# A change to a kernel

A Trainium2 kernel in raw Bass. Each change is traced through the code before it is run; then its result is given, and at the end why.

## The inputs

From the reference program:

~~~python
D_MODEL = 1024
BATCH = 1
SEQ = 256
DEPTH = 2
HEAD_DIM = 64
NSA_HEADS = 8
NSA_KV_HEADS = 2
NSA_GROUP = NSA_HEADS // NSA_KV_HEADS
MOBA_HEADS = 8
MIX_WIDTH = (NSA_HEADS + MOBA_HEADS) * HEAD_DIM
ROT_DIM = HEAD_DIM // 4
ROPE_THETA = 500000.0
CMP_LEN = 32
CMP_STRIDE = 16
CMP_HIDDEN = 256
SLC_BLOCK = 64
SLC_TOPN = 16
WINDOW = 512
MOBA_BLOCK = 256
MOBA_TOPK = 3
Q_BLOCK = 128
SLC_CHUNK = 128
MOBA_CHUNK = 32
D_FF = 2816
EPS = 1e-6
NEG = -1e30
FORCE_BONUS = 1e4
NSA_Q_COLS = NSA_HEADS * HEAD_DIM
NSA_KV_COLS = 3 * 2 * NSA_KV_HEADS * HEAD_DIM
NSA_GATE_COLS = NSA_HEADS * 3
MOBA_COLS = 3 * MOBA_HEADS * HEAD_DIM
IN_COLS = NSA_Q_COLS + NSA_KV_COLS + NSA_GATE_COLS + MOBA_COLS
RW_HEADS = 8
RW_HEAD_DIM = 64
RW_WIDTH = RW_HEADS * RW_HEAD_DIM
RW_DECAY_RANK = 64
RW_ICLR_RANK = 64
RW_GATE_RANK = 128
RW_COLS = 3 * RW_WIDTH + RW_DECAY_RANK + RW_ICLR_RANK + RW_GATE_RANK
RW_GN_EPS = 64e-5
RET_HEADS = 4
RET_QK_DIM = 64
RET_V_DIM = 128
RET_CHUNK = 128
def setup_inputs(seed=0):
    out = dict(first_inputs(seed))
    for name, value in second_inputs(seed + 1).items():
        if name != "x":
            out[name + "_2"] = value
    return out
def setup_inputs(seed=0):
    import zlib
    import numpy as np
    out = dict(_drawn_inputs(seed))
    spreads = {}
    factors = {'norm_ffn1': 3.579,
     'norm_mix': 4.318,
     'pos_ck': 8.0,
     'norm_ffn2': 4.128,
     'rw_w_up_2': 8.0,
     'rw_a0_2': 6.018,
     'rw_k_k_2': 4.867,
     'rw_k_a_2': 4.236,
     'rw_lnx_g_2': 5.402,
     'rw_lnx_b_2': 8.0,
     'sg_ln_g_2': 6.443,
     'sg_ln_b_2': 23.897,
     'ffn_conv_b_2': 4.942,
     'sg_b_2': 3.03}
    for name, (base, spread) in spreads.items():
        noise = np.random.default_rng([zlib.crc32(name.encode()), seed]).standard_normal(out[name].shape)
        drawn = base * np.exp(spread * noise) if base else spread * noise
        out[name] = __import__('jax').numpy.asarray(drawn.astype(out[name].dtype))
    for name, factor in factors.items():
        out[name] = (out[name] * factor).astype(out[name].dtype)
    return out
~~~

## The kernel

This version passes the check below. Parts that the changes do not touch are left out, as marked.

~~~python
from collections import Counter
from contextlib import ExitStack
import concourse.bass as bass
import numpy as np
from concourse import mybir
F32 = mybir.dt.float32
ALU = mybir.AluOpType
ACT = mybir.ActivationFunctionType
AX = mybir.AxisListType.X
P = 128
D = 1024
KT = D // P
S = 256
NT = S // P
DEPTH = 2
D_FF = 2816
# ... lines 17 to 32 left out
FF_W = 2 * P
N_CHUNK = D_FF // FF_W
# ... lines 35 to 57 left out
    at, place = 0, {}
# ... lines 59 to 81 left out
def norm_scalar(act, c, ph, t, before=None, between=None):
    s, n0 = ph.s, ph.n0
    for half in range(2):
        n, cols = 2 * t + half, slice(half * D // 2, (half + 1) * D // 2)
        if before:
            before.x_ready(act, t, half)
# ... lines 88 to 137 left out
def turned_high_scalar(act, c, banks, ph, high, of=BLOCKS):
# ... lines 139 to 142 left out
def turned_low_vector(dve, c, banks, ph, high, low, of=BLOCKS):
# ... lines 144 to 147 left out
NORM_COUNTS = dict(sumsq_ready=4, sum_ready=2, root_ready=2, rstd_ready=2, h_ready=4, turned=4, hT_high=4, hT_ready=4)
class Phase:
    prev = nxt = start = final = tables = None
# ... lines 151 to 172 left out
class FfnMemory:
    def __init__(self, at, name, place):
        part = KT * FF_W
        def block(kind, col):
            return at(f"{name}_{kind}_{col}", col, [P, part], F32R if "split" in kind else F32)[:]
        self.hT = at(f"{name}_hT_split", place["hT"], [P, 2, KT, S], F32R)
        self.act = at(f"{name}_act_split", place["act"], [P, 2, 2, 2, S], F32R)
        self.arrived = [[block(f"arrived_gate_up{slot}", col) for col in cols] for slot, cols in enumerate(place["arrived"])]
        self.arrived_down = block("arrived_down", place["arrived_down"])
        self.parts = [[[block(f"split_gate_up{slot}", col) for col in cols] for cols in place["parts"][slot]] for slot in range(2)]
        self.down_parts = [[block("split_down", col) for col in cols] for cols in place["down_parts"]]
        if "taps" in place:
            self.taps = at(f"{name}_taps", place["taps"], [P, 2, CONV_W])
def blocks(first, *shape):
    width = KT * FF_W
    if not shape:
        return first
    step = width * int(np.prod(shape[1:]))
    return [blocks(first + n * step, *shape[1:]) for n in range(shape[0])]
def ffn_phase(nc, c, phase, mem, gain, weights, factor=0.5, conv=None, turn_banks=FIRST_BANKS, row_banks=(4, 5), same_as=None):
    ph = Phase(nc, phase, "gain_loaded gate0 gate1 up0 up1 down gate_high gu_high gu_split "
                          "down_high down_split hidden_ready silu_ready product_ready act_high act_ready down_done "
# ... lines 195 to 197 left out
    hT_parts, act_parts = mem.hT, mem.act
# ... lines 199 to 202 left out
    hT = (hT_parts[:, 0], hT_parts[:, 1])
# ... lines 204 to 211 left out
    LOOPS = (N_CHUNK - LOOP0) // 2
    LAST = N_CHUNK - 1
    assert LOOP0 + 2 * LOOPS == N_CHUNK
    def tap(slot, which, f, j):
        at = (which * 2 + f) * 4 + j
        return taps[:, slot, at:at + 1]
    def arrived(part, slot):
        return mem.arrived_down if part == 2 else mem.arrived[slot][part]
    def flat(a):
        return a.rearrange("p k n -> p (k n)")
    def load_gate(sp):
        if ph.prev:
            ph.prev.free_first(sp)
        sp.dma_start(arrived(0, 0), weights[0:P, :]).then_inc(s["gate0"], 16)
    def sync(sp):
        def load_gu(i, slot, reuse):
            if reuse:
                sp.wait_ge(s["gu_split"], n0["gu_split"] + i * 2 - 2)
            for part in range(2):
                sp.dma_start(arrived(part, slot), weights[bass.ds(i * (3 * P) + part * P, P), :]
                             ).then_inc(s[gu_loaded[part][slot]], 16)
        def load_down(i, slot, reuse):
            if reuse:
                sp.wait_ge(s["down_split"], n0["down_split"] + i)
            sp.dma_start(arrived(2, slot), weights[bass.ds(i * (3 * P) + 2 * P, P), :]).then_inc(s["down"], 16)
# ... lines 237 to 249 left out
        sp.dma_start(arrived(1, 0), weights[P:2 * P, :]).then_inc(s["up0"], 16)
# ... lines 251 to 273 left out
    def scalar(act):
        def high_part(i, slot, n_loads, reuse, part):
# ... lines 276 to 278 left out
            act.activation(flat(w[part][slot][0]), arrived(part, slot), ACT.Copy).then_inc(s["gu_high"], 1)
# ... lines 280 to 282 left out
        def high_down(i, slot, reuse):
# ... lines 284 to 286 left out
            act.activation(flat(w[2][slot][0]), arrived(2, slot), ACT.Copy).then_inc(s["down_high"], 1)
        def high_first(part, h):
            act.wait_ge(s[gu_loaded[part][0]], n0[gu_loaded[part][0]] + 16)
            ks = slice(4 * h, 4 * h + 4)
            value = arrived(part, 0).rearrange("p (k n) -> p k n", k=KT)[:, ks]
# ... lines 292 to 295 left out
        def turned_high(of=BLOCKS):
            turned_high_scalar(act, c, turn_banks, ph, hT[0], of)
# ... lines 298 to 356 left out
        last_load = 16 * (N_CHUNK // 2)
# ... lines 358 to 367 left out
    def low_part(dve, i, slot, part):
        dve.wait_ge(s["gu_high"], n0["gu_high"] + i * 2 + part - 1)
        high, low = w[part][slot]
        dve.tensor_tensor(flat(low), arrived(part, slot), plain(flat(high)), ALU.subtract).then_inc(s["gu_split"], 1)
    def low_up(dve, q):
# ... lines 373 to 375 left out
        value = arrived(1, 0).rearrange("p (k n) -> p k n", k=KT)[:, ks]
        dve.tensor_tensor(low[:, ks], value, plain(high[:, ks]), ALU.subtract).then_inc(s["gu_split" if q == 3 else "up_split"], 1)
    def turned_low(dve, of):
        turned_low_vector(dve, c, turn_banks, ph, hT[0], hT[1], of)
    def low_gate(dve, h):
# ... lines 381 to 383 left out
        value = arrived(0, 0).rearrange("p (k n) -> p k n", k=KT)[:, ks]
        dve.tensor_tensor(low[:, ks], value, plain(high[:, ks]), ALU.subtract).then_inc(s["gu_split" if h else "gate_low"], 1)
# ... lines 386 to 398 left out
    def vector(dve):
# ... lines 400 to 402 left out
        def low_down(i, slot):
            dve.wait_ge(s["down_high"], n0["down_high"] + i + 1)
            high, low = w[2][slot]
            dve.tensor_tensor(flat(low), arrived(2, slot), plain(flat(high)), ALU.subtract).then_inc(s["down_split"], 1)
# ... lines 407 to 481 left out
    def tensor(pe):
        def rows(t, part, ks):
            toks = slice(t * P, (t + 1) * P)
            high, low = w[part][0]
            for k in ks:
                if part == 0 and k % 4 == 0:
                    pe.wait_ge(s["hT_ready"], n0["hT_ready"] + 2 * t + k // 4 + 1)
                last = matmul3(pe, c.ps[row_banks[t]][:, part * S:(part + 1) * S], (hT[0][:, k, toks], hT[1][:, k, toks]),
# ... lines 490 to 500 left out
        def hidden_by_rows():
            pe.wait_ge(s["gate_low"], n0["gate_low"] + 1)
            rows(0, 0, range(0, 4))
            pe.wait_ge(s["gu_split"], n0["gu_split"] + 1)
# ... lines 505 to 509 left out
            pe.wait_ge(s["gu_split"], n0["gu_split"] + 2)
# ... lines 511 to 520 left out
        def hidden(i, slot, after_first=None):
            for f in range(2):
                bank = c.ps[2 * slot + f]
                for part in range(2):
                    if after_first and f == 0 and part == 1:
                        after_first()
                    pe.wait_ge(s["gu_split"], n0["gu_split"] + i * 2 + part + 1)
                    high, low = w[part][slot]
                    for k in range(KT):
                        last = matmul3(pe, bank[:, part * S:(part + 1) * S],
                                       (high[:, k, f * P:(f + 1) * P], low[:, k, f * P:(f + 1) * P]),
                                       (hT[0][:, k, :], hT[1][:, k, :]), k == 0, k == KT - 1)
# ... lines 533 to 537 left out
        def down(i, slot, first=False):
            pe.wait_ge(s["down_split"], n0["down_split"] + i + 1)
# ... lines 540 to 553 left out
            hidden(i * 2 + LOOP0 + 1, 0)
            down(i * 2 + LOOP0, 1)
        hidden(LAST - 1, 1)
        down(LAST - 2, 0)
        hidden(LAST, 0)
        pe.wait_ge(s["down_split"], n0["down_split"] + LAST)
        pe.wait_ge(s["act_ready"], n0["act_ready"] + 2 * LAST)
        for t in range(NT if conv is not None else 1):
            for half in range(2):
                for f in range(2):
                    down_bank(1, f, t, half, False, False)
        pe.wait_ge(s["down_split"], n0["down_split"] + N_CHUNK)
        pe.wait_ge(s["act_ready"], n0["act_ready"] + 2 * N_CHUNK)
        for half in range(2):
            down_bank(0, 0, 0, half, False, False)
            down_bank(0, 1, 0, half, False, True).then_inc(s["bank_done"], 1)
        for half in range(2):
            if half and ph.nxt:
                ph.nxt.turn_first(pe)
            for f in range(2 if conv is None else 0):
                down_bank(1, f, 1, half, False, False)
            if half and ph.nxt:
                ph.nxt.turn_early(pe)
            down_bank(0, 0, 1, half, False, False)
            down_bank(0, 1, 1, half, False, True).then_inc(s["bank_done"], 1)
    def free_gain(sp):
        sp.wait_ge(s["h_ready"], n0["h_ready"] + 2 * NT)
    def free_first(sp):
        sp.wait_ge(s["gu_split"], n0["gu_split"] + 2 * N_CHUNK)
    def free_down(sp):
        sp.wait_ge(s["down_split"], n0["down_split"] + N_CHUNK)
    def free_parts(act):
        act.wait_ge(s["hidden_ready"], n0["hidden_ready"] + 2 * N_CHUNK)
    even, odd = 16 * (N_CHUNK - N_CHUNK // 2), 16 * (N_CHUNK // 2)
    ph.counts = Counter(gain_loaded=16, gate0=even, up0=even, gate1=odd, up1=odd, down=16 * N_CHUNK, gu_split=2 * N_CHUNK, gu_high=2 * N_CHUNK - 2,
                        gate_high=2, gate_low=1, up_high=2, up_split=3, rows_ready=2, rows_copied=2,
                        down_high=N_CHUNK, down_split=N_CHUNK, down_done=N_CHUNK - 2, bank_done=2 * NT, residual_done=2 * NT,
                        **{name: 2 * N_CHUNK for name in "hidden_ready silu_ready product_ready act_high act_ready".split()},
                        **NORM_COUNTS)
    ph.free_gain, ph.free_first, ph.free_second, ph.free_down, ph.free_parts = free_gain, free_first, free_first, free_down, free_parts
    ph.sync, ph.scalar, ph.vector, ph.tensor = sync, scalar, vector, tensor
    ph.vector_split, ph.vector_norm = vector_split, vector_norm
    ph.turn_early, ph.vector_between, ph.load_gate = turn_early, vector_between, load_gate
    return ph
RING = 3
UNIT = KT * 2 * P
class Ring:
    def __init__(self, ph, used, use_counts, arrived, parts):
        self.arrived, self.parts = arrived, parts
        self.s, self.n0, self.used, self.use_counts = ph.s, ph.n0, used, use_counts
    def load(self, sp, n, src):
        if n >= RING:
            sp.wait_ge(self.s["unit_split"], self.n0["unit_split"] + n - RING + 1)
        width = src.shape[1]
        sp.dma_start(self.arrived[n % RING][:, 0:width], src).then_inc(self.s[f"unit{n % RING}"], 16)
    def high(self, eng, n, width=UNIT, part=None):
        eng.wait_ge(self.s[f"unit{n % RING}"], self.n0[f"unit{n % RING}"] + 16 * (n // RING + 1))
        if n >= RING:
            eng.wait_ge(self.s[self.used], self.n0[self.used] + self.use_counts[n - RING])
        cols = slice(0, width) if part is None else slice(part * width // 4, (part + 1) * width // 4)
        eng.activation(self.parts[n % RING][0][:, cols], self.arrived[n % RING][:, cols], ACT.Copy
                       ).then_inc(self.s["unit_high"], 4 if part is None else 1)
    def low(self, eng, n, width=UNIT, part=None):
        slot = n % RING
        cols = slice(0, width) if part is None else slice(part * width // 4, (part + 1) * width // 4)
        eng.wait_ge(self.s["unit_high"], self.n0["unit_high"] + 4 * n + (4 if part is None else part + 1))
        last = eng.tensor_tensor(self.parts[slot][1][:, cols], self.arrived[slot][:, cols],
                                 plain(self.parts[slot][0][:, cols]), ALU.subtract)
        if part in (None, 3):
            last.then_inc(self.s["unit_split"], 1)
    def operand(self, n, first, width):
        return tuple(self.parts[n % RING][lo][:, first:first + width] for lo in range(2))
RING_NAMES = " unit0 unit1 unit2 unit_high unit_split"
def both(parts, *index):
    return tuple(parts[(slice(None), lo, *index)] for lo in range(2))
FIRST_BASE = 45568
N_JOBS = 20
JOBS_FIRST = 10
N_WORK = 3 * NT * 4 * NH + 3 * NT * P + NT * NH
W_UNIT = KT * (2 * P + GATE_COLS)
# ... lines 634 to 640 stand in the diff
    c.attention = at("attention", 4128, [P, 10 * S + N_WORK])
    c.branch_rows = at("branch_rows", 4128 + 10 * S + N_WORK, [P, 3, Q_COLS])
    c.wc2 = at("w_cmp2", 12320, [P, 2, 2, 2, DH])
    c.pos = at("pos", 43632 + W_UNIT, [P, 2, CJ])
    c.raw = at("raw", 12832, [P, N_TURNED, S])
    c.rot = at("rot", 17440, [P, N_ROT, S])
    c.vtok = at("v_tokens", 21024, [P, NT, 2 * P + Q_COLS])
    c.gates = at("gates", 22560, [P, NT, GATE_COLS])
    c.kc = at("k_cmp", 22608, [P, GROUPS, 16])
    c.vc = at("v_cmp_by_head", 22640, [P, NH, DH])
    widths = (UNIT, W_UNIT, UNIT)
    c.units_arrived = [at(f"mixer_arrived{n}", col, [P, w]) for n, (col, w) in enumerate(zip((23152, 43632, 25200), widths))]
    c.units_parts = [[at(f"mixer_parts{n}_{lo}", col + lo * w, [P, w], F32R)[:] for lo in range(2)] for n, (col, w) in enumerate(zip((27248, 35440, 31344), widths))]
    c.roots = at("roots", 40064, [P, S])[:]
    c.cos_rooted = at("cos_rooted", 40320, [P, S])[:]
    c.sin_rooted = at("sin_rooted", 40576, [P, S])[:]
    c.score_scale = at("score_scale", 40832, [P, NT])[:]
    c.spread = c.h[:, 1, 0:NT * P].rearrange("p (t n) -> p t n", t=NT)
    c.cos_part = c.work[:, 0:2 * S].rearrange("p (a n) -> p a n", a=2)
    c.kcols = c.h[:].rearrange("p t d -> p (t d)")[:, 0:2 * GROUPS * CJ * N_CMP].rearrange(
        "p (v j g n) -> p v j g n", v=2, g=GROUPS, j=CJ)
    hid_w = 2 * 2 * GROUPS * 16
    c.hid = c.work[:, 2 * S:2 * S + hid_w].rearrange("p (v f g n) -> p v f g n", v=2, f=2, g=GROUPS)
    c.hid_rows = c.work[:, D - P:D]
    c.hid_v = c.work[:, 2 * S + hid_w:2 * S + hid_w + 2 * NH * 16].rearrange("p (f g r n) -> p f g r n", f=2, g=GROUPS, r=REP)
Q_T, KS_T, KW_T, MQ_T, MK_T = 0, 4, 5, 6, 10
N_ROT = 14
CMP_T = N_ROT
N_TURNED = N_ROT + 4
W_IN = 2 * P + 4 * P + 2 * P + 2 * P + GATE_COLS + 3 * Q_COLS
WI_UNITS = [(n * 2 * P, 2 * P) for n in range(4)] + [(8 * P, 2 * P + GATE_COLS)]
WI_UNITS += [(10 * P + GATE_COLS + n * 2 * P, 2 * P) for n in range(6)]
def w_in_columns():
    def head(first, n):
        return list(range(first + n * DH, first + (n + 1) * DH))
    def kv(which):
        return Q_COLS + which * GROUPS * DH
    order = []
    for which in (0, 1):
        for g in range(GROUPS):
            order += head(kv(which), g)
    for j in range(REP):
        order += head(0, j) + head(0, REP + j)
    for which in (2, 4, 3, 5):
        order += head(kv(which), 0) + head(kv(which), 1)
    order += range(kv(6), IN_COLS)
    assert len(order) == W_IN
    return order
def attention_units():
    units = []
    for t in range(NT):
        units += [(t, b, r + g * REP) for b in (1, 2) for r in range(REP) for g in range(GROUPS)]
    return units + [(t, 3, h) for t in range(NT) for h in range(NH)]
NSA_COUNTS = dict(gain_loaded=16, unit0=80, unit1=80, unit2=80, pos_loaded=32, wc1_loaded=32, wc2_loaded=64,
                  hid_turned=1, hid_copied=1, pad_ready=2, unit_high=60, copied=20, gelu_ready=1, exp_ready=48, pT_ready=48, cmp_exp=1,
                  oT_high=4, unit_split=15, kcols_ready=1, sin_done=14, rotated=14, repeated=1, masked=48,
                  kv_copied=2, cmp_masked=1, cmp_max_ready=1, cmp_shifted=1, cmp_kept=1, cmp_sum_ready=1,
                  norm_step=25, cmp_pT_ready=1, branch_read=6, nsa_done=2, oT_ready=4, nsa_added=2, moba_done=2,
                  residual_done=4, projected=21, swapped=14, hid_ready=1, scored=48, kv_ready=1, p_turned=48,
                  cmp_scored=4, added=48, cmp_turned=1, cmp_summed=2, o_turned=4, nsa_out=2, out_ready=4,
                  roots_turned=1, scaled=2,
                  **{**NORM_COUNTS, "sum_ready": 1, "root_ready": 1, "rstd_ready": 2})
def nsa_phase(nc, c, gain, w_in, pos, w_c1, w_c2, w_out, same_as=None):
    ph = Phase(nc, "nsa",
                                "gain_loaded pos_loaded wc1_loaded wc2_loaded projected copied swapped sin_done rotated "
                                "kcols_ready pad_ready hid_ready gelu_ready repeated kv_ready kv_copied cmp_scored cmp_masked "
                                "cmp_max_ready cmp_shifted cmp_exp cmp_kept cmp_sum_ready cmp_turned cmp_pT_ready cmp_summed "
                                "hid_turned hid_copied scored masked exp_ready p_turned pT_ready added norm_step branch_read nsa_done moba_done o_turned "
                                "roots_turned scaled oT_high oT_ready nsa_out nsa_added out_ready residual_done" + NORM_NAMES + RING_NAMES, same_as)
    s, n0 = ph.s, ph.n0
    jobs = [(0, v * P, "both_ways", CMP_T + 2 * v) for v in range(2)]
    jobs += [(1 + j // 2, j % 2 * P, "rotate", Q_T + j) for j in range(4)]
    jobs += [(3, 0, "rotate", KS_T), (3, P, "rotate", KW_T), (4, 0, "tokens", 0), (4, 0, "tokens", 1)]
    jobs += [(5 + j // 2, j % 2 * P, "rotate", MQ_T + j) for j in range(8)]
    jobs += [(9 + half, 0, "values", 1 + half) for half in range(2)]
    N_IN = len(WI_UNITS)
    N_UNITS = N_IN + KT // 2
    assert len(jobs) == N_JOBS
    last_job = [max(i for i, job in enumerate(jobs) if job[0] == u) for u in range(N_IN)]
    ring = Ring(ph, "projected", [last + 1 for last in last_job] + [N_JOBS + 1], c.units_arrived, c.units_parts)
    rotated_jobs = [i for i, j in enumerate(jobs) if j[2] == "rotate"]
    at = 0
    def scratch(n):
        nonlocal at
        at += n
        return c.attention[:, at - n:at]
    units = attention_units()
    N_ATT = len(units)
    LAG = 3
    scores = [scratch(S) for _ in range(3)]
    BATCH = 4
    N_PLACES = 6
    probs = [scratch(S) for _ in range(4)] + [c.raw[:, n, :] for n in (KS_T, KW_T)]
    probsT = [scratch(S) for _ in range(3)] + [c.raw[:, CMP_T + n, :] for n in range(3)]
    low = scratch(NT * 4 * NH)
    total = scratch(NT * 4 * NH)
    weight = scratch(NT * 4 * NH)
    cs, cp, cpT = scratch(NT * P), scratch(NT * P), scratch(NT * P)
    c_low = scratch(NT * NH)
    parts = [c.branch_rows[:, b] for b in range(3)]
    o = c.h
    hid_bank = kv_bank = c.ps[4]
    ROOT_BANK = c.ps[5]
    KV_K, KV_V, CMP_S = 128, 192, 256
    NSA_T = 2 * NH
    MOBA = NT * NSA_T
    def n_done(t, b):
        return t * NSA_T + b * NH if b < 3 else MOBA + (t + 1) * NH
    def column(t, b, h):
        return (t * 4 + b) * NH + h
    def operands(t, b, h):
        if b == 3:
            rows = slice((h % 2) * DH, (h % 2 + 1) * DH)
            return rows, MQ_T + h // 2, MK_T + h // 2, 2 * P + h * DH
        g = h // REP
        return slice(g * DH, (g + 1) * DH), Q_T + h % REP, (KS_T, KW_T)[b - 1], (b - 1) * P + g * DH
    def job_bank(i):
        return c.ps[i % 4 if i < JOBS_FIRST else 0]
    def sum_bank(t, b):
        return c.ps[4 + b] if b < 3 else c.ps[4 + t]
    def score_place(u):
        return c.ps[1 + u % 2 * 2][:, 0:(units[u][0] + 1) * P]
    def turned_place(u):
        return c.ps[7][:, u % 2 * S:u % 2 * S + (units[u][0] + 1) * P]
    def out_bank(t, k, half):
        return c.ps[(4, 1)[half] if t == 0 and k >= 4 else (0, 2)[half]]
    def o_bank(n):
        return c.ps[(2, 6, 6, 6)[n]]
    def o_part(n):
        return n % 2, slice(n // 2 * 4, n // 2 * 4 + 4)
    N_PIECES = 24
    def job_of_piece(p):
        return (JOBS_FIRST + p // 2, p % 2 == 1) if p < 16 else (N_JOBS - 2 + (p - 16) // 4, p % 4 == 3)
    def width(n):
        return KT * WI_UNITS[n][1] if n < N_IN else 2 * D
    PIECE_AT = {u: p for p, u in enumerate(u for u in range(MOBA) if u % 4 != 3)}
    ENDS_AT = {u: job_of_piece(p)[0] for u, p in PIECE_AT.items() if job_of_piece(p)[1]}
    TURN_AT = {u + 1: job for u, job in ENDS_AT.items() if job < N_JOBS - 2}
    O_TURN = {31: 0, 40: 1, 47: 2}
    READ_AT = {12: (0, 1), 17: (0, 0), 20: (0, 2), 28: (1, 1), 30: (1, 0), 36: (1, 2)}
    BRANCH_ORDER = list(READ_AT.values())
    SUM_AT = {22: 0, 38: 1}
    OUT_STEPS = {34 + n: (0, n % 4, n // 4) for n in range(8)} | {44 + n: (1, n // 2, n % 2) for n in range(8)}
    SPLIT_AT = {u + q: (jobs[job][0] + RING, q) for u, job in ENDS_AT.items() if job == last_job[jobs[job][0]] for q in range(4)}
    SPLIT_AT |= {q: (jobs[JOBS_FIRST - 1][0] + RING, q) for q in range(4)}
    SPLIT_AT |= {47 + q: (N_UNITS - 1, q) for q in range(4)}
    N_STEPS = N_ATT + LAG + 1
    def sync(sp):
        prev, before = ph.prev.s, ph.prev.n0
        ph.prev.free_gain(sp)
        load_gain(sp, c, gain, s["gain_loaded"])
        at = 0
        sp.wait_ge(prev["gu_split"], before["gu_split"] + 2 * N_CHUNK - 2)
        for n in range(N_IN):
            ring.load(sp, n, w_in[:, at:at + width(n)])
            at += width(n)
            if n == RING - 1:
                for kv in range(2):
                    sp.dma_start(c.pos[:, kv, :], pos[kv].rearrange("(j u) d -> (u d) j", u=2),
                                 allow_slow_non_contiguous=True).then_inc(s["pos_loaded"], 16)
                sp.wait_ge(prev["gu_split"], before["gu_split"] + 2 * N_CHUNK)
                sp.dma_start(c.wc1[:, 1], w_c1[1].rearrange("(j p) n -> p j n", p=P)).then_inc(s["wc1_loaded"], 16)
                for kv in range(2):
                    for u in range(2):
                        sp.dma_start(c.wc2[:, kv, :, u], w_c2[kv].rearrange("(j p) n -> p j n", p=P)).then_inc(s["wc2_loaded"], 16)
            if n == RING:
                sp.wait_ge(prev["bank_done"], before["bank_done"] + 2 * NT)
                sp.dma_start(c.wc1[:, 0], w_c1[0].rearrange("(j p) n -> p j n", p=P)).then_inc(s["wc1_loaded"], 16)
        for n in range(N_IN, N_UNITS):
            ring.load(sp, n, w_out[(n - N_IN) * P:(n - N_IN + 1) * P, :])
    def gpsimd(pool):
        pool.wait_ge(ph.prev.s["act_ready"], ph.prev.n0["act_ready"] + 2 * N_CHUNK)
        pool.memset(c.hid, 0.0).then_inc(s["pad_ready"], 1)
        pool.memset(c.kc[:], 0.0).then_inc(s["pad_ready"], 1)
    def scalar(act):
        def copy_job(i):
            unit, _, kind, to = jobs[i]
            bank = job_bank(i)
            act.wait_ge(s["projected"], n0["projected"] + i + 1)
            if kind == "rotate":
                last = act.activation(c.raw[:, to, :], bank[:, 0:S], ACT.Copy)
            elif kind == "both_ways":
                act.wait_ge(s["scaled"], n0["scaled"] + i + 1)
                for g in range(GROUPS):
                    rows = slice(g * DH, (g + 1) * DH)
                    act.activation(c.raw[0:DH, to + g, :], c.raw[rows, MQ_T + i, :], ACT.Copy)
                    last = act.activation(c.raw[DH:P, to + g, 0:S - 1], c.raw[rows, MQ_T + i, 1:S], ACT.Copy)
            elif kind == "tokens":
                root = c.stat[:, 4 + to:5 + to]
                act.activation(c.gates[:, to], bank[:, 2 * P:2 * P + GATE_COLS], ACT.Sigmoid, scale=root)
                last = act.activation(c.vtok[:, to, 0:2 * P], bank[:, 0:2 * P], ACT.Copy, scale=root)
            else:
                for t in range(NT):
                    last = act.activation(c.vtok[:, t, to * S:(to + 1) * S], bank[:, t * S:(t + 1) * S], ACT.Copy,
                                          scale=c.stat[:, 4 + t:5 + t])
            last.then_inc(s["copied"], 1)
        def high_after(i):
            unit = jobs[i][0]
            if i == last_job[unit]:
                ring.high(act, unit + RING, width(unit + RING))
        def exponent(u):
            keys = (units[u][0] + 1) * P
            col = column(*units[u])
            act.wait_ge(s["masked"], n0["masked"] + u + 1)
            if u >= N_PLACES:
                act.wait_ge(s["p_turned"], n0["p_turned"] + u - N_PLACES + 1)
            act.activation(probs[u % N_PLACES][:, 0:keys], scores[u % 3][:, 0:keys], ACT.Exp, scale=-1.0,
                           bias=low[:, col:col + 1], accum_out=total[:, col:col + 1]).then_inc(s["exp_ready"], 1)
        def copy_probs(u):
            keys = (units[u][0] + 1) * P
            act.wait_ge(s["p_turned"], n0["p_turned"] + u // 2 * 2 + 2)
            if u >= N_PLACES:
                act.wait_ge(s["added"], n0["added"] + u - N_PLACES + 1)
            act.activation(probsT[u % N_PLACES][:, 0:keys], turned_place(u), ACT.Copy).then_inc(s["pT_ready"], 1)
        def o_high(n):
            t, ks = o_part(n)
            act.wait_ge(s["o_turned"], n0["o_turned"] + n + 1)
            act.wait_ge(s["projected"], n0["projected"] + N_JOBS)
            act.activation(c.hT_parts[:, 0, ks, t * P:(t + 1) * P], o_bank(n)[:].rearrange("p (k n) -> p k n", k=4),
                           ACT.Copy).then_inc(s["oT_high"], 1)
        def squares(t, half):
            n, cols = 2 * t + half, slice(half * D // 2, (half + 1) * D // 2)
            ph.prev.x_ready(act, t, half)
            act.activation(c.raw[:, 2 * n:2 * n + 2, :].rearrange("p a n -> p (a n)"), c.x[:, t, cols], ACT.Square,
                           accum_out=c.stat[:, n:n + 1]).then_inc(s["sumsq_ready"], 1)
        def first_high(*of):
            turned_high_scalar(act, c, FIRST_BANKS, ph, c.hT_parts[:, 0], of)
        ring.high(act, 0, width(0))
        root_table(act, c)
        squares(0, 0)
        squares(0, 1)
        first_high(0, 1)
        squares(1, 0)
        first_high(2)
        squares(1, 1)
        first_high(3)
        ring.high(act, 1, width(1))
        act.wait_ge(s["sum_ready"], n0["sum_ready"] + 1)
        act.activation(c.stat[:, 6:8], c.stat[:, 4:6], ACT.Sqrt, bias=c.eps, scale=1.0 / D).then_inc(s["root_ready"], 1)
        ring.high(act, 2, width(2))
        act.wait_ge(s["rstd_ready"], n0["rstd_ready"] + 1)
        act.wait_ge(s["projected"], n0["projected"] + 2)
        high_after(1)
        for i in range(JOBS_FIRST):
# ... lines 885 to 1364 left out
        self.of = {key: self.sb[:, at:at + n] for key, (at, n) in place.items()}
# ... lines 1366 to 1419 left out
def first_block(nc, c, c2, a, start, tables2, out):
    def ffn(l, name, same_as=None, **banks):
        return ffn_phase(nc, c, "ffn", c.ffn, a[f"norm_{name}"][l], a[name][l], same_as=same_as, **banks)
# ... lines 1423 to 1425 left out
    def follow(before, ph):
        before.nxt, ph.prev = ph, before
    first_map(nc, c)
    ffn1 = ffn(0, "ffn1")
# ... lines 1430 to 1432 left out
    ffn2 = ffn(0, "ffn2", ffn1, turn_banks=(3, 7, 5, 6), row_banks=(4, 7))
    follow(ffn1, nsa1)
    follow(nsa1, ffn2)
    ffn3 = ffn(1, "ffn1", ffn2)
    follow(ffn2, ffn3)
    nsa2 = nsa(1, nsa1)
    ffn4 = ffn(1, "ffn2", ffn3, turn_banks=(3, 7, 5, 6), row_banks=(4, 7))
# ... lines 1440 to 1496 left out
def final_norm_phase(nc, c, name, gain, out):
# ... lines 1498 to 1500 left out
    def sync(sp):
        sp.wait_ge(ph.prev.s["act_ready"], ph.prev.n0["act_ready"] + 2 * N_CHUNK)
# ... lines 1503 to 1559 left out
             for part in range(2) for i in range(DH // 4)]
RET_PARTNER = list(range(DH // 4, DH // 2)) + list(range(DH // 4))
PROJECT_COLS = [RET_OFF + 512, 512, 768, 1536, 0, 256, 1024, 1280, RET_OFF, RET_OFF + 256]
PROJECT_COLS += [RET_OFF + 768] + [SG_OFF + 512, SG_OFF + 768] + [RET_OFF + 1024, RET_OFF + 1280] + [SG_OFF, SG_OFF + 256]
CONV_W = 16
def second_constants():
    c = {}
    half = DH // 2
    inv = (1.0 / (np.float32(10000.0) ** np.linspace(0.0, 1.0, half, dtype=np.float32))).astype(np.float32)
    ang = np.arange(S, dtype=np.float32)[:, None] * inv[None, :]
    cos, sin = np.ones((P, S), np.float32), np.zeros((P, S), np.float32)
    for row, d in enumerate(RET_ORDER[:P]):
        i, sign = d % half, 1 if d % DH >= half else -1
        cos[row], sin[row] = np.cos(ang[:, i]), sign * np.sin(ang[:, i])
    c["ret_cos"], c["ret_sin"] = cos, sin
    gamma = 1.0 - 2.0 ** (-5.0 - np.arange(RET_H))
    j, i = np.arange(P)[:, None], np.arange(S)[None, :]
    for h in range(RET_H):
        first = np.where(i >= j, gamma[h] ** np.maximum(i - j, 0), 0)
        c[f"ret_decay{h}"] = np.concatenate([first, first[:, :P]], 1).astype(np.float32)
    s, t = np.arange(P)[:, None], np.arange(P)[None, :]
    before, until = (s < t).astype(np.float32), (s <= t).astype(np.float32)
    c["rw_mask"] = np.concatenate([before, until, before, until], 1)
    s, t = np.arange(P)[:, None] % DH, np.arange(DH)[None, :]
    c["below"] = (s > t).astype(np.float32)
    c["eye"] = (s == t).astype(np.float32)
    c["level0_t"] = ((s // 2 == t // 2) & (s % 2 < t % 2)).astype(np.float32)
    for level in range(1, LEVELS - 1):
        b = 2**level
        low = (s // (2 * b) == t // (2 * b)) & (s % (2 * b) >= b) & (t % (2 * b) < b)
        c[f"level{level}"] = low.astype(np.float32)
    s, t = np.arange(P)[:, None], np.arange(P)[None, :]
    c["same_head"] = (s // DH == t // DH).astype(np.float32)
    c["head_pair"] = (s // DH == np.arange(2)[None, :]).astype(np.float32)
    c["rw_eps"] = np.full((P, 1), 64e-5, np.float32)
    c["ones"] = np.ones((P, P), np.float32)
    return c
SECOND_BASE = 58112
def second_map(nc, c):
    def at(name, col, shape, dtype=F32):
        return nc.alloc_sbuf_tensor_at(name, shape, dtype, offset=SECOND_BASE + 4 * col)
    c.hT_parts = at("normed_T_parts", 9344, [P, 2, KT, S], F32R)
    c.vecs = at("vectors", 4096, [P, 40])
    c.mu, c.w0, c.a0, c.k_k, c.k_a, c.r_k = (c.vecs[:, a:b] for a, b in
                                             ((0, 14), (14, 18), (18, 22), (22, 26), (26, 30), (30, 34)))
    c.low_rank = at("low_rank", 4136, [P, 2 * RW_W])
    c.vt = at("rw_v_tokens", 5160, [P, NT, RW_W])
    c.ret_rot = at("ret_rot", 6184, [P, 4, S])
    c.ret_v = at("ret_v", 7208, [P, NT, RET_H * RET_V])
    c.ret_g = at("ret_g", 8232, [P, NT, RET_H * RET_V])
    c.st = at("row_stats", 9256, [P, 64])
    kept = at("rw_kept", 0, [P, 4, PAIRS * S])
    c.gt = at("rw_g_tokens", 13440, [P, NT, RW_W])
    c.bonus = at("rw_bonus", 14464, [P, NT, NH])
    c.rw_small = at("rw_small", 9320, [P, 3, PAIRS, NT])
    LOCAL = 14480
    local = at("rw_local", LOCAL, [P, 8, PAIRS * S])
    c.rw = [local[:, n] for n in range(6)] + [kept[:, n] for n in range(4)] + [local[:, n] for n in (6, 7)]
    c.kr = kept[:, 2:4].rearrange("p a n -> p (a n)").rearrange("p (j c n) -> p j c n", j=PAIRS, c=NT)
    c.ret_raw = at("ret_raw", LOCAL + 8192, [P, 4, S])
    c.thin = at("thin", LOCAL + 9224, [P, 2, S])
    c.units_arrived = [at(f"rw_project_arrived{n}", col, [P, UNIT])[:] for n, col in enumerate((36656, 38704, 40752))]
    c.units_parts = [[at(f"rw_project_parts{n}_{lo}", col, [P, UNIT], F32R)[:] for lo, col in enumerate(cols)]
                     for n, cols in enumerate(((24272, 26320), (28368, 34512), (30416, 32464)))]
    c.first_arrived = [at(f"first_project_arrived{n}", col, [P, UNIT])[:] for n, col in enumerate((28368, 40752, 36560))]
    c.first_parts = [[at(f"first_project_parts{n}_{lo}", col, [P, UNIT], F32R)[:] for lo, col in enumerate(cols)]
                     for n, cols in enumerate(((24272, 26320), (38608, 34512), (30416, 32464)))]
    c.pairs_of = at("pairs", LOCAL, [P, UNITS, 3 * P])[:]
    c.z_t = at("inverse_T", LOCAL + 6144, [P, UNITS, P])[:]
    c.inner = at("inner", LOCAL + 8192, [P, 2, 512])
    c.rhs0 = at("rw_rhs", LOCAL + 9216, [P, RW_W])
    c.sg_ws = c.inner[:, 0].rearrange("p (g n) -> p g n", g=4)
    c.sg_squares = c.inner[:, 1]
    c.sg_wsT = c.work[:, 0:RW_W].rearrange("p (g n) -> p g n", g=4)
    c.sg_ln = c.low_rank[:].rearrange("p (a n) -> p a n", a=2)
    c.z = at("inverse", 37584, [P, UNITS, P])[:]
    c.low = at("level_rows", 39632, [P, 2, 512])
    c.a_rows = at("a_rows", 34512, [P, UNITS, P])[:]
    c.y_parts = at("branches_T", 26320, [P, 2, 2, 4, S], F32R)
    c.half_arrived = [at(f"mix_arrived{n}", col, [P, HALF_UNIT])[:] for n, col in enumerate((40752, 41776, 36560))]
# ... lines 1640 to 1646 stand in the diff
class HalfUnits:
    NAMES = "half0 half1 half2 half_high half_split used"
    def __init__(self, c, s, layer):
        self.arrived, self.parts, self.s, self.layer = c.half_arrived, c.half_parts, s, layer
    def loads_of(self, n):
        in_layer = len(range(n % RING, N_HALF_UNITS, RING))
        return 16 * (self.layer * in_layer + n // RING + 1)
    def split_of(self, n):
        return self.layer * N_HALF_UNITS + n + 1
    def used_of(self, n):
        return self.layer * (N_HALF_UNITS - RING) + n + 1
    def load(self, sp, n, src):
        if n >= RING:
            sp.wait_ge(self.s["half_split"], self.split_of(n - RING))
        sp.dma_start(self.arrived[n % RING], src).then_inc(self.s[f"half{n % RING}"], 16)
    def high(self, act, n):
        act.wait_ge(self.s[f"half{n % RING}"], self.loads_of(n))
        if n >= RING:
            act.wait_ge(self.s["used"], self.used_of(n - RING))
        act.activation(self.parts[n % RING][:, 0], self.arrived[n % RING], ACT.Copy).then_inc(self.s["half_high"], 1)
    def low(self, dve, n):
        dve.wait_ge(self.s["half_high"], self.split_of(n))
        high, low = both(self.parts[n % RING])
        dve.tensor_tensor(low, self.arrived[n % RING], plain(high), ALU.subtract).then_inc(self.s["half_split"], 1)
    def operand(self, n, first, width):
        return tuple(self.parts[n % RING][:, lo, first:first + width] for lo in range(2))
def rw_project_phase(nc, c, gain, w_in, vecs, w_up, a_up, g_up, halves, mix_w, spatial, arrived, parts, half_after):
    ph = Phase(nc, "rw_project", "gain_loaded vecs_loaded low_loaded "
                               "projected copied keep_ready mixed "
                               "thin_ready small_ready z_ready kk_ready heads_summed norm_ready "
                               "swapped rotated v_turned rk_ready bonus_ready g_ready "
                               "dve_step centred exps_ready ws_loaded ln_loaded ws_turned "
                               "sg_summed sg_mean sg_squared sg_rooted" + NORM_NAMES + RING_NAMES)
    s = ph.s
    jobs = [(0, 0, "ret_v", 0)]
    jobs += [(1 + n // 2, n % 2 * P, "rw", to) for n, to in enumerate(
        [(K_, j) for j in range(4)] + [("thin", j) for j in range(2)] + [(which, j) for which in (R_, V_) for j in range(4)])]
    jobs += [(8 + j // 2, j % 2 * P, "ret", j) for j in range(4)]
    jobs += [(10 + n, 0, kind, (n + 1) % 2) for n, kind in enumerate("ret_v sg_v sg_v ret_g ret_g sg_u sg_u".split())]
    bank_of = [5, 0, 1, 6, 7, 4, 5, 0, 1, 0, 1, 4, 5, 0, 1, 4, 5, 0, 1] + [(5, 0, 1)[n % 3] for n in range(len(jobs) - 19)]
    RET = 15
    LATE = RET + 4
    LOAD_SPATIAL = 14
    N_UNITS = len(PROJECT_COLS)
    last_job = [max(i for i, job in enumerate(jobs) if job[0] == u) for u in range(N_UNITS)]
    ring = Ring(ph, "projected", [last + 1 for last in last_job], arrived, parts)
    mu_of = {K_: 4, R_: 0, V_: 8, "thin": 12}
    N_RW = 14
    rw = c.rw
    rw3 = [a.rearrange("p (j n) -> p j n", j=PAIRS) for a in rw]
    rw4 = [a.rearrange("p (j c n) -> p j c n", j=PAIRS, c=NT) for a in rw]
    kr = c.kr.rearrange("p j c (x n) -> p j c x n", x=2)
    sg = c.h[:].rearrange("p t (x n) -> p t x n", x=2)
    own = c.st[:, 0:N_RW]
    def mixed_place(to):
        which, j = to
        return c.thin[:, j, :] if which == "thin" else rw3[which][:, j]
    def mix_column(to):
        m = mu_of[to[0]] + to[1]
        return slice(m, m + 1)
    def sync(sp):
        prev, before = ph.prev.s, ph.prev.n0
        ph.prev.free_gain(sp)
        load_gain(sp, c, gain, s["gain_loaded"])
        sp.wait_ge(prev["hidden_ready"], before["hidden_ready"] + 2 * N_CHUNK - 2)
        for n in range(N_UNITS):
            ring.load(sp, n, w_in[n * P:(n + 1) * P, :])
            if n == 1:
                sp.wait_ge(prev["down_split"], before["down_split"] + N_CHUNK)
                sp.wait_ge(prev["act_ready"], before["act_ready"] + 2 * N_CHUNK)
                sp.dma_start(c.vecs[:, 0:34], vecs).then_inc(s["vecs_loaded"], 16)
                if ph.final:
                    ph.final.load(sp)
                    ph.tables.load(sp)
                sp.wait_ge(prev["bank_done"], before["bank_done"] + 2 * NT)
            if n == 2:
                sp.dma_start(c.low_rank[0:DH, 0:RW_W], w_up).then_inc(s["low_loaded"], 16)
                sp.dma_start(c.low_rank[DH:P, 0:RW_W], a_up).then_inc(s["low_loaded"], 16)
                sp.dma_start(c.low_rank[:, RW_W:], g_up).then_inc(s["low_loaded"], 16)
            if n == LOAD_SPATIAL:
# ... lines 1727 to 1739 left out
    def scalar(act):
        act.wait_ge(ph.prev.s["gu_split"], ph.prev.n0["gu_split"] + 2 * N_CHUNK)
# ... lines 1742 to 1970 left out
    def tensor(pe):
# ... lines 1972 to 1988 left out
        def project(lo, hi):
            for i in range(lo, hi):
# ... lines 1991 to 1995 left out
                before = max([j for j in range(i) if bank_of[j] == bank_of[i]], default=None)
                if before is not None:
                    if jobs[before][2] == "rw":
                        pe.wait_ge(s["mixed"], before)
                    else:
                        pe.wait_ge(s["copied"], before + 1)
# ... lines 2002 to 2111 left out
    order = [("gate", 0, 1), ("gate", 0, 2), ("gate", 1, 1), ("gate", 1, 2)]
# ... lines 2113 to 2840 left out
def second_block(nc, c, a, out, halves, rw_project):
    for l in range(DEPTH):
        scan_mix = scan_mix_phase(nc, c, a["rw_lnx_g_2"][l].rearrange("h d -> (h d)"),
                                  a["rw_lnx_b_2"][l].rearrange("h d -> (h d)"), halves[l], a["mix_w"][l])
        conv_ffn = ffn_phase(nc, c, "conv_ffn", c.conv_ffn, a["norm2_g_2"][l], a["conv_ffn"][l], 1.0, a["conv"][l])
        last = l + 1 == DEPTH
        project = final_norm_phase(nc, c, "final", a["final_g_2"], out) if last else rw_project(l + 1)
        scan_mix.nxt, conv_ffn.prev = conv_ffn, scan_mix
        conv_ffn.nxt, project.prev = project, conv_ffn
        with nc.Block() as block:
            @block.sync
            def _(sp):
                scan_mix.sync(sp)
                conv_ffn.sync(sp)
# ... lines 2855 to 2859 left out
            def _(act):
                scan_mix.scalar(act)
                conv_ffn.scalar(act)
                project.scalar(act)
            @block.vector
            def _(dve):
                scan_mix.vector(dve)
                conv_ffn.vector(dve)
# ... lines 2868 to 2870 left out
            def _(pe):
                scan_mix.tensor(pe)
                conv_ffn.tensor(pe)
                if not last:
                    project.tensor(pe)
        end_phases(nc, scan_mix, conv_ffn, project)
def chunked(gate, up, down):
    gate, up = (x.reshape(DEPTH, KT, P, N_CHUNK, 1, FF_W).transpose(0, 3, 4, 2, 1, 5).reshape(DEPTH, N_CHUNK, 1, P, -1)
                for x in (gate, up))
    down = down.reshape(DEPTH, N_CHUNK, 1, FF_W // P, P, D).transpose(0, 1, 2, 4, 3, 5).reshape(DEPTH, N_CHUNK, 1, P, -1)
    return np.concatenate([gate, up, down], 2).reshape(DEPTH, N_CHUNK * 3 * P, -1)
def by_partition(w):
    return w.reshape(DEPTH, KT, P, -1).transpose(0, 2, 1, 3).reshape(DEPTH, P, -1)
def laid_out(a):
# ... lines 2885 to 2914 left out
    a["conv"] = conv.reshape(DEPTH, 4, 2, N_CHUNK, 2, P).transpose(0, 3, 5, 2, 4, 1).reshape(DEPTH, N_CHUNK * P, CONV_W)
    for name in ("ffn1", "ffn2"):
        a[name] = chunked(*(a.pop(f"w_{name}_{part}") for part in ("gate", "up", "down")))
    up = a.pop("ffn_w_up_2")
    a["conv_ffn"] = chunked(up[:, :, :D_FF], up[:, :, D_FF:], a.pop("ffn_w_down_2"))
# ... lines 2920 to 2932 left out
~~~

## The check

Each version is built for the chip and then run in the instruction-level simulator with its race detector on. The run must end, and the outputs must be finite and agree with the reference within bounds. A version can fail by a data race, a semaphore race, a deadlock, NaN or inf, wrong values, a read of memory that it has not written, or a refusal by the build. The simulator fills memory that was never written with NaN and refuses most reads of bytes that still belong to an earlier tile. The race detector takes semaphore waits and drains, with what follows from them, as order. Queue order serves between TensorE's matmuls and transposes, except in the row-tile case below; on another engine it does not order a compute instruction's write after an earlier compute instruction's read, whatever the distance. It also counts as data races, when nothing orders them, two engines on one PSUM bank and 32-partition quadrant, reads included; two matmuls from different row tiles of one tiling mode into one bank and quadrant; and two Pool instructions in which different Q7 cores both read or both write the same 16 partitions, the cores being counted from each operand's start partition. A wait on an engine's compute instruction covers its earlier compute instructions. Most reads of SBUF or PSUM bytes last written under another tensor's name are refused, padding included.

## Change 1, to the kernel above

~~~diff
--- before.py
+++ after.py
@@ -634,7 +634,7 @@
 def first_map(nc, c):
     def at(name, col, shape, dtype=F32):
         return nc.alloc_sbuf_tensor_at(name, shape, dtype, offset=FIRST_BASE + 4 * col)
-    c.ffn = FfnMemory(at, "ffn", dict(hT=32, act=4128, arrived_down=6176, arrived=(blocks(9200, 2), blocks(23152, 2)),
+    c.ffn = FfnMemory(at, "ffn", dict(hT=32, act=4144, arrived_down=6304, arrived=(blocks(9200, 2), blocks(23152, 2)),
                                       parts=(blocks(13296, 2, 2), blocks(27248, 2, 2)), down_parts=blocks(35440, 2, 2)))
     c.hT_parts = at("mixer_T_parts", 32, [P, 2, KT, S], F32R)
     c.wc1 = at("w_cmp1", 4128, [P, 2, CJ, CMP_HID])
@@ -1640,7 +1640,7 @@
     c.half_parts = [at(f"mix_parts{n}", col, [P, 2, HALF_UNIT], F32R) for n, col in enumerate((30416, 32464, 24272))]
     c.y_rw_parts = at("rw_T_parts", 7208, [P, 2, 4, S], F32R)
     c.merged_parts = at("merged_parts", LOCAL, [P, 2, KT, S], F32R)
-    c.conv_ffn = FfnMemory(at, "conv_ffn", dict(hT=18656, act=30432, arrived=(blocks(8240, 2), blocks(26320, 2)), arrived_down=12368,
+    c.conv_ffn = FfnMemory(at, "conv_ffn", dict(hT=18656, act=30448, arrived=(blocks(8240, 2), blocks(26320, 2)), arrived_down=12368,
                                                 parts=(blocks(48, 2, 2), ((36656, 38704), (24240, 40752))),
                                                 down_parts=((14512, 16560), (32560, 34608)), taps=22752))
 R_, K_, V_, A_, LW, KK, BH, KH, KR, KR2, E1, E2 = range(12)
~~~

### Trace

1. Hunk by hunk.
   - `first_map`: `act` moves 4128→4144 and `arrived_down` 6176→6304. Shapes are unchanged.
   - `second_map`: conv `act` moves 30432→30448. No semaphore, bank or instruction changes.

2. Extents in the first map, in 4-byte columns.
   - `hT` is 2·8·256 = 4096 columns, so 32..4128.
   - `act` is 2·2·2·256 = 2048 columns, now 4144..6192.
   - `arrived_down` is KT·FF_W = 2048 columns, now 6304..8352 (before 6176..8224).
   - `blocks(9200, 2)` gives 9200 and 11248, ending at 13296.

   Nothing overlaps inside `FfnMemory`: 6192 < 6304 and 8352 < 9200. Column starts keep every operand aligned to its 4-byte dtype.

3. Which other tensors share the moved columns?
   - `attention` has N_WORK = 192+768+16 = 976, so 4128..7664.
   - `branch_rows` is 7664..9200.
   - `wc1` starts at 4128 with two halves. `wc2` starts at 12320, so the halves are 4096 columns each (CJ = 16, CMP_HID = 256): `wc1[:, 0]` is 4128..8224 and `wc1[:, 1]` is 8224..12320.

   The old `arrived_down` ended exactly at 8224. The new one covers 8224..8352 of `wc1[:, 1]`, which is 128 columns or 512 bytes per partition.

4. What orders the write of `wc1[:, 1]`? In `nsa_phase.sync`, at n == RING-1 = 2, there is `sp.wait_ge(prev["gu_split"], before["gu_split"] + 2 * N_CHUNK)`, then the DMA into `c.wc1[:, 1]`. Earlier waits there are `free_gain` (`h_ready`) and `gu_split` at 20. N_CHUNK is 2816/256 = 11, so the wait is for 22. No `down_split` wait is printed on this path. `bank_done` is waited only at n == RING, after this DMA has been issued, and guards `wc1[:, 0]`.

5. Who still uses `arrived_down`? For chunk 10, `load_down` waits `down_split` 10 and then writes all 2048 columns. Scalar reads them with `act.activation(flat(w[2][slot][0]), arrived(2, slot), ACT.Copy)`. Vector reads them again in `low_down`, which increments `down_split` to 11. These reads include columns 8224..8352, and the DMA write does too.

6. Does `gu_split` 22 imply that `down_split` 11 has happened? The last gate/up split increments come from `low_part(dve, 10, 0, part)`, which waits only on `gu_high` and reads `arrived(part, slot)`. The exact vector order near the end is left out. The tensor side shows the intent: `hidden(LAST, 0)` consumes gate/up splits first, and only then come the waits for `down_split` LAST and, later, N_CHUNK. For down chunk 10, `down_parts` has two slots, so its slot was last used by `down(LAST - 2, 0)`; the gate/up slot 0 parts were last used by `hidden` of chunk 8, which precedes that. The gate/up split can therefore come earlier, and nothing printed puts `low_down(10)` before the last `low_part`. Separate SP DMAs are not ordered either: the Trainium skill's DMA page says two DMAs through the same engine are not ordered and that the completion semaphore is what orders them. The SP queue therefore does not close the pair.

7. Could the unit loads before it delay it enough? `ring.load` for n = 0, 1, 2 has n < RING and takes no wait. Those DMAs are only issued, so they order nothing.

8. The reverse direction, ffn2 after nsa. The new tail 8224..8352 lies in `branch_rows` part 1 (8176..8688), which the old buffer already touched over 8176..8224. Columns 6176..6192 pass from `arrived_down` to `act`, inside attention scratch used before the FFN's first product. The exact nsa `free_down` body is left out; this is secondary.

9. The handover from ffn4 to `second_map`. The new `arrived_down` runs from byte 45568+4·6304 = 70784, so second columns 3168..5216. It covers `vecs`, `low_rank` and the first 56 columns of `vt` (5160). `rw_project.sync` waits `down_split` + N_CHUNK before `vecs`, and `low_rank` loads follow it. `vt` comes from a late job, behind units loaded after that wait. This place holds.

10. Conv hunk: `act` is now 30448..32496. Slot 1 arrivals end at 30416 and the second pair of `down_parts` starts at 32560, so it is clear of both. Against `half_parts` and `units_parts` at 32464 the overlap grows from 16 to 32 columns, with the same tensors as before. No new partner appears.

11. Ranking: the overlap of `wc1[:, 1]` with `arrived_down` is the finding. The DMA write can meet scalar and vector reads of chunk 10's down weights behind a `gu_split` wait that does not cover them. Wrong values could follow, but the unordered accesses are met first. The forecast is a data race in the first block.

Verdict before the run: it fails with a data race (chance of passing: 5 in 100).

### Result

The version failed with a data race.

~~~text
RaceCondition: Single-core race (core 0)
WRITE(w_cmp1_72) without proper synchronization with prior op WRITE(ffn_arrived_down_6304_58) that updates ffn_down to 176, but this WRITE only waited on ffn_down >= 160. Both are SDMA packets (numbered per (queue, engine) ring, over the whole run, in the order their producers registered them): prior is packets on HWDGE queue of SP (qSPDynamicHW) engines 0,1,2,3,4,5,6,7,8,9,10,11,12,13,14,15 (#37 on engine 0); current is packets on HWDGE queue of SP (qSPDynamicHW) engines 0,1,2,3,4,5,6,7,8,9,10,11,12,13,14,15 (#44 on engine 0): same ring (engine 0), but no packet from #37 up to (not including) [cut]
Prior Instruction I-257 :  SP DMACopy wait:S[ffn_down_split]>=10 out=[dt.float32@ffn_arrived_down_6304_58_set:[[2048, 128], [1, 2048]]] in=[dt.float32@in_ffn1_set+8388608:[[2048, 128], [1, 2048]]] queue=qSPDynamicHW mode=Copy oob_is_err=True cce_op=AluOpType.bypass single_packet=False ant_dge_precooked=True  update:S[ffn_down]+=16
Current Instruction I-267 :  SP DMACopy wait:S[ffn_gu_split]>=22 out=[dt.float32@w_cmp1_72_set+4096:[[8192, 128], [256, 16], [1, 256]]] in=[dt.float32@in_w_cv1_set:[[256, 128], [32768, 16], [1, 256]]] queue=qSPDynamicHW mode=Copy oob_is_err=True cce_op=AluOpType.bypass single_packet=False ant_dge_precooked=True  update:S[nsa_wc1_loaded]+=16
~~~

## Trying a fix

Steps 3 to 6 hold: I-267 writes `w_cmp1` half 1 after `ffn_gu_split` 22, while I-257 fills `ffn_arrived_down` to `ffn_down` 176; only 160 is covered. The message is cut. A `down_split` 11 wait must supply that order; `act=4144` leaves no conflict-free slot below 8224.

~~~diff
--- before.py
+++ after.py
@@ -800,4 +800,5 @@
                                  allow_slow_non_contiguous=True).then_inc(s["pos_loaded"], 16)
                 sp.wait_ge(prev["gu_split"], before["gu_split"] + 2 * N_CHUNK)
+                ph.prev.free_down(sp)
                 sp.dma_start(c.wc1[:, 1], w_c1[1].rearrange("(j p) n -> p j n", p=P)).then_inc(s["wc1_loaded"], 16)
                 for kv in range(2):
~~~

`free_down` waits for `down_split` 11, reached after the last low split, which follows the high copy and the landed load. Thus the prior write and both reads precede the new DMA. No count or address changes. A deadlock is unlikely because SP already waits for the later `bank_done` at unit 3. The remaining risk is a second race hidden by the first, likely at the left-out nsa `free_down` beside `branch_rows`, or in the conv hunk's 16 wider columns. Chance of passing: 86 in 100.

The patched version passed the check.

The run confirms that the added `free_down` wait orders the pair and that the build shows no second fault or deadlock; the patched version was not run on a chip. The fault is cured and every moved offset stays. The `wc2` loads queued behind it now wait for `down_split` 11 too. That the last low split follows the landed load rests in part on the left-out waits of `high_down`; the pass bears it out. "must supply" is too strong, since the `bank_done` wait at unit 3 would also serve. The conv hunk was not tested alone.

## Why change 1 failed

A load may overwrite a shared buffer only when waits or drains, with what follows from them, order it after the old buffer's fill and its compute readers. The message applies this rule to the fill, and the Trainium skill's DMA page agrees: the completion semaphore orders two DMAs, their queue does not. Before the change `arrived_down` ended exactly where `wc1[:, 1]` starts, so this DMA needed no order after the last down load or its readers. A chip could be harmed: either weight block can be overwritten in the shared columns (not run).

The trace in hindsight. Step 3 decided it, and steps 4 to 6 found the missing order. Step 11 put first that the write "can meet scalar and vector reads", a hazard of the same missing order, while the message pairs the two DMA writes, which step 6 had already noted as unordered.

Step 9 says the moved buffer "covers `vecs`, `low_rank` and the first 56 columns of `vt`"; from 3168 it also covers `rw_kept` up to 4096, 928 columns that were not examined. Step 6 rested on a left-out Vector order; the result settles that `gu_split` 22 does not imply the last down load. Step 8's view of the nsa handover and step 9's writer of `vt` also rested on left-out lines; the patched version's pass supports both places.

To carry over. When a buffer in a hand-placed SBUF map moves, recompute both its ends against every tensor of the phases before and after it, and check that each newly overlapping access is ordered, directly or through other waits, against the accesses to that buffer and not only to a neighbour.
